# A change to a kernel

A Trainium2 kernel in raw Bass. Each change is traced through the code before it is run; then its result is given, and at the end why.

## The inputs

From the reference program:

~~~python
D_MODEL = 1024
BATCH = 1
SEQ = 512
DEPTH = 2
GRID_W = 64
CTX_LEN = 256
Q_BLOCK = 128
WINDOW = 128
ROPE_BASE = 10000.0
EPS = 1e-6
NEG_INF = -1e30
MLA_HEADS = 8
MLA_NOPE = 64
MLA_ROPE = 32
MLA_V = 64
MLA_Q_RANK = 256
MLA_KV_RANK = 256
GQA_HEADS = 8
GQA_KV_HEADS = 2
GQA_DIM = 64
WIN_HEADS = 8
WIN_KV_HEADS = 2
WIN_DIM = 64
CONV_CH = 512
CONV_K = 3
AB_MIX = MLA_HEADS * MLA_V + GQA_HEADS * GQA_DIM
AB_SPLIT = (MLA_Q_RANK, MLA_KV_RANK, MLA_ROPE,
            GQA_HEADS * GQA_DIM, GQA_KV_HEADS * GQA_DIM, GQA_KV_HEADS * GQA_DIM,
            AB_MIX)
AB_IN = sum(AB_SPLIT)
CD_MIX = WIN_HEADS * WIN_DIM + CONV_CH
CD_SPLIT = (WIN_HEADS * WIN_DIM, WIN_KV_HEADS * WIN_DIM, WIN_KV_HEADS * WIN_DIM,
            CONV_CH, CONV_CH, CONV_CH, CD_MIX)
CD_IN = sum(CD_SPLIT)
PLE_DIM = 256
HEAD_DIM = 128
MIX_WIDTH = D_MODEL
N_HEADS_A = MIX_WIDTH // (2 * HEAD_DIM)
A_QK_DIM = HEAD_DIM // 2
A_V_DIM = HEAD_DIM
N_HEADS_B = MIX_WIDTH // (2 * HEAD_DIM)
QBLK = 128
def setup_inputs(seed=0):
    out = dict(first_inputs(seed))
    for name, value in second_inputs(seed + 1).items():
        if name != "x":
            out[name + "_2"] = value
    return out
def setup_inputs(seed=0):
    import zlib
    import numpy as np
    out = dict(_drawn_inputs(seed))
    spreads = {}
    factors = {'mla_cq_gain': 8.0,
     'mla_ckv_gain': 3.149,
     'mla_q_gain': 8.0,
     'mla_k_gain': 8.0,
     'gqa_q_gain': 8.0,
     'gqa_k_gain': 8.0,
     'win_q_gain': 8.0,
     'win_k_gain': 8.0,
     'win_sink': 8.0,
     'norm_g_2': 5.91,
     'b_forget_2': 8.0,
     'qn_a_2': 8.0,
     'kn_a_2': 8.0,
     'qn_b_2': 8.0,
     'kn_b_2': 8.0,
     'lam_q1_2': 8.0,
     'lam_k1_2': 8.0,
     'lam_q2_2': 2.894,
     'subln_g_2': 8.0,
     'qn_c_2': 8.0,
     'kn_c_2': 8.0}
    for name, (base, spread) in spreads.items():
        noise = np.random.default_rng([zlib.crc32(name.encode()), seed]).standard_normal(out[name].shape)
        drawn = base * np.exp(spread * noise) if base else spread * noise
        out[name] = jnp.asarray(drawn.astype(out[name].dtype))
    for name, factor in factors.items():
        out[name] = (out[name] * factor).astype(out[name].dtype)
    return out
~~~

## The kernel

This version passes the check below. Parts that the changes do not touch are left out, as marked.

~~~python
import math
from contextlib import ExitStack
import numpy as np
import concourse.bass as bass
from concourse import mybir
F32 = mybir.dt.float32
F32R = mybir.dt.float32r
I32 = mybir.dt.int32
ACT = mybir.ActivationFunctionType
ALU = mybir.AluOpType
AX = mybir.AxisListType
P = 128
D = 1024
KT = D // P
NX, NC = 4, 2
NT = NX + NC
XT = list(range(NX))
CT = list(range(NX, NT))
ALL = XT + CT
CW = 512
RAW, SPL = 3, 2
# ... lines 22 to 54 left out
    sel = np.zeros((P, 2))
# ... lines 56 to 60 left out
        self.chunks, self.units, self.splits = [], [], 0
    def chunk(self, name, w, tiles, lhs, evac, split=True, form="row", kts=KT, slabs=2):
# ... lines 63 to 71 left out
def build(nc, io, out, known):
# ... lines 73 to 79 left out
    def to(name, key, by=1):
        s = sem(name)
        counts[name] += by
        assert (name, key) not in noted, (name, key)
        noted[name, key] = counts[name]
        return s, by
    def at(name, key):
        if known is None:
            return sem(name), 1
        return sem(name), known[name, key]
    with ctx:
        def sb(name, shape, dt=F32):
            return ctx.enter_context(nc.sbuf_tensor(name, shape, dt))
        def same_place(*tensors):
            sizes, made = [], []
            for group in tensors:
                inner = ExitStack()
                made.append([inner.enter_context(nc.sbuf_tensor(n, s, d)) for n, s, d in group])
                inner.close()
                sizes.append(sum(4 * math.prod(s[1:]) for _, s, _ in group))
            ctx.enter_context(nc.sbuf_tensor(tensors[0][0][0] + "_place", [P, max(sizes) // 4], F32))
            return [t for group in made for t in group]
        ident = sb("ident", [P, P])
# ... lines 103 to 107 left out
        mod_b = sb("mod_b", [P, 2, 24])
        modc = sb("modc", [P, 2, 24, 2])
# ... lines 110 to 116 left out
        sel = sb("sel", [P, 2])
        silu_pad = sb("silu_pad", [P, KT, 32])
# ... lines 119 to 128 left out
        row_ssq = sb("row_ssq", [P, 2, 8])
        row_rstd = sb("row_rstd", [P, 8])
# ... lines 131 to 138 left out
        ang, turns, mod_row = same_place([("ang", [P, NX, 24], F32), ("turns", [P, NX, 24], F32)], [("mod_row", [P, P], F32)])
        rx = sb("rx", [P, NT, D])
        rz = sb("rz", [P, NT, D])
        gate = sb("gate", [P, 2, D])
# ... lines 143 to 151 stand in the diff
            [("kTg", [P, 2, NT * P], F32R), ("qTl", [P, 2, NT * P], F32R), ("kTl", [P, 2, NT * P], F32R)],
            [("beside_hi", [P, KT, NT * P], F32), ("k_beside", [P, KT, NT * P], F32)],
            [("kTw", [P, KT, NT * P], F32R)])
# ... lines 155 to 170 stand in the diff
        colb, colc = buf6, buf3
        colh = cq[:, :, :].rearrange("p t n -> p (t n)")[:, 0:NX * CW].rearrange("p (c n) -> p c n", c=NX)
        colz = rz[:, 0:NX, CW:D]
        psum = ctx.enter_context(nc.psum_tensor("psum", [P, 8, 512], F32))
        psum_flat = psum[:, :, :].rearrange("p b n -> p (b n)")
        tri, ones = gate[:, 1, 0:P], gate[:, 1, P:2 * P]
        def raw_of(u):
            s_, w_ = u["id"] % RAW, u["chunk"]["width"]
# ... lines 179 to 202 left out
        ST = {}
        def stage(name, items):
            ST[name] = [plan.chunk(f"{name}{i}" if len(items) < 10 else f"{name}_{i}", *it[0], **it[1]) for i, it in enumerate(items)]
        def mod_stage(name, parts):
            stage(name, [((io["mod_w"][i][:, m * P:(m + 1) * P], [0], "silu_c", ("dve", "mod")),
# ... lines 208 to 215 stand in the diff
        wuq, wukv = io["mla_w_uq"][0], io["mla_w_ukv"][0]
        stage("up", [proj(wuq[:, 0:384], ALL, "cT0", ("act", "mq0"), kts=2), proj(wuq[:, 384:768], ALL, "cT0", ("act", "mq1"), kts=2),
                     proj(wukv[:, 0:512], ALL, "cT2", ("act", "mkv0"), kts=2), proj(wukv[:, 512:1024], ALL, "cT2", ("act", "mkv1"), kts=2)])
        mod_stage("modb", [(0, m) for m in range(16, 24)] + [(1, m) for m in range(24)])
        stage("out1", [proj(wout1[:, a:a + 512], tiles, "hT", ("dve", f"res{a // 512}")) for tiles in (XT, CT) for a in (0, 512)])
# ... lines 221 to 248 left out
                    first_bank += len(c["tiles"])
# ... lines 250 to 252 left out
        for u in plan.units:
# ... lines 254 to 256 left out
            s_ = min(range(slots), key=lambda i: -1 if latest[i] is None else latest[i]["split"])
# ... lines 258 to 280 left out
        def modulation_of(i, k, t):
            s_ = int(t in CT)
# ... lines 283 to 298 left out
        turns_at = {
# ... lines 300 to 304 left out
            ("out3", 1, 2): [("g3", 0, 2)], ("out3", 1, 3): [("g3", 2, 4)],
            ("sig3", 0, 1): [("g3", 4, 6)], ("sig3", 0, 2): [("g3", 6, 8)],
            ("in4", 0, -1): [("h4", 0, 4)], ("in4", 0, 1): [("h4", 4, 6)], ("in4", 0, 2): [("h4", 6, 8)],
            ("out4", 0, 3): [("p4", 0, 2)],
# ... lines 309 to 315 stand in the diff
            turns_at["out1", 0, u] = [("m1", 2 * u + 2, 2 * u + 4, XT)]
            turns_at["out1", 1, u] = [("m1", 2 * u + 2, 2 * u + 4, CT)]
        del turns_at["in2", 0, 2]
# ... lines 319 to 329 left out
        def groups_of(name, k0, k1, tiles=None):
            return [(k, g) for k in range(k0, k1) for g in turn[name]["groups"] if tiles is None or g == tiles]
# ... lines 332 to 334 left out
        for name in turn:
            for k in range(turn[name]["slabs"]):
                n_ = len(turn[name]["groups"])
                early = any(where[2] == -1 and item[0] == name and item[1] <= k < item[2]
                            for where, items in turns_at.items() for item in items)
                for i, g in enumerate(turn[name]["groups"]):
# ... lines 341 to 347 stand in the diff
        def units_of(name):
            if name in ("gqa", "mla"):
                return [(h, t) for h in range(8) for t in (0, 4, 1, 5, 2, 3)]
# ... lines 351 to 432 left out
        def preps_of(name):
            out_, d = [], (P if name in STACKED else DK[name])
            qT, kT, _, _ = temps(name)
# ... lines 436 to 469 left out
        def parts_of(name, p_):
            key, _, _, tiles, dst, d = p_
# ... lines 472 to 482 left out
            return ("heads_copied_v" if p_[0] in [q_[0] for q_ in prep_times(name)[-1]] else "heads_copied", (name, p_[0]))
        BEFORE = {"gqa": {("up", 2): (0, 2), ("up", 3): (2, 4)}, "win": {("in2", 5): (0, 2), ("in2", 6): (2, 3)},
                  "diff": {("in3", 7): (0, 1), ("in3", 8): (1, 2)}, "odd": {("in4", 6): (0, 1), ("in4", 7): (1, 2)}}
# ... lines 486 to 491 stand in the diff
            return [(name, p_) for name, where in BEFORE.items() if place in where
                    for p_ in prep_times(name)[-1][slice(*where[place])]]
        def next_heads(name, j):
# ... lines 495 to 527 left out
        def rope_parts(kind, view, t):
            if kind == "grid64":
                v = view.rearrange("p h (b s x) -> p h b s x", b=2, s=2)
                c_, s_ = grid64[:, 0, t], grid64[:, 1, t]
            elif kind == "grid32":
                v = view[:, :, 64:96].rearrange("p h (b s x) -> p h b s x", b=2, s=2)
                c_, s_ = grid32[:, 0, t], grid32[:, 1, t]
            else:
# ... lines 536 to 539 left out
                s_ = sin2[:, t, a:a + half_].unsqueeze(1)
# ... lines 541 to 544 left out
        def evac_of(cname, t):
            return ("evac_" + CHUNK_OF[cname]["evac"][0], (cname, t))
        def last_unit(name, h):
            return max(j for j, (a, _) in enumerate(units_of(name)) if a == h)
# ... lines 549 to 555 stand in the diff
                kind, h = ("mla", 2 * k + 1) if k < 4 else ("gqa", 2 * (k - 4) + 1)
                return [("mixed", (kind, last_unit(kind, h)))]
            if name == "m2":
                return [("mixed", ("win", last_unit("win", 2 * k + 1)))]
# ... lines 560 to 574 left out
        def ahead_of(name):
            return [u for c in ST[name] for u in c["units"]][:SPL]
# ... lines 577 to 591 left out
        def _(eng):
            def load(dst, src, name, key):
                few = name in ("load_small", "load_c")
                eng.dma_start(dst, src, allow_slow_non_contiguous=few).then_inc(*to(name, key, 16))
            def weights(u):
                c, s = u["chunk"], u["id"] % RAW
                if u["id"] >= RAW:
                    before = plan.units[u["id"] - RAW]
                    if before["split"] is None:
                        eng.wait_ge(*at("unit_used", before["id"]))
                    else:
                        eng.wait_ge(*at("split_lo", before["id"]))
                src = c["w"][u["k0"] * P:(u["k0"] + u["slabs"]) * P, :].rearrange("(k p) n -> p k n", p=P)
                load(raw_of(u), src, f"load_w{s}", u["id"])
# ... lines 606 to 610 left out
            load(cvec[0:8, :], io["c"][0].rearrange("(k p) -> k p", p=P), "load_c", 0)
            load(cvec[8:16, :], io["c_ctx"].rearrange("(k p) -> k p", p=P), "load_c", 1)
            load(ident[:, :], io["k_ident"], "load_c", 2)
# ... lines 614 to 625 stand in the diff
                      (bias_causal[:, :], io["k_bias_causal"]), (bias_window[:, :], io["k_bias_window"]),
                      (freq[:, :], io["k_freq"][0].partition_broadcast(P)),
                      (pos_i[:, :], io["positions_2"][0].rearrange("(t p) -> p t", p=P)),
                      (gain_c[:, 0, :], io["norm_g_2"][0].rearrange("(k p) -> p k", p=P)),
                      (gain_c[:, 1, :], io["norm_g_2"][1].rearrange("(k p) -> p k", p=P)),
# ... lines 631 to 638 stand in the diff
            for c in ST["in1"][1:]:
                for u in c["units"]:
                    weights(u)
# ... lines 642 to 650 left out
            for t in CT:
                eng.wait_ge(*at(*summed("out1", t, 1)))
# ... lines 653 to 680 left out
        def _(eng):
            reader = {}
            def bank_free(b):
                if b in reader:
                    eng.wait_ge(*at(*reader[b]))
            def turn_group(name, k, g):
                b = bank_of[name, k, g[0]]
                for w_ in dict.fromkeys(w_ for t in g for w_ in turn_ready(name, t, k)):
                    eng.wait_ge(*at(*w_))
                bank_free(b)
                for n_, t in enumerate(g):
                    mm = eng.transpose(psum[:, b, n_ * P:(n_ + 1) * P], turn[name]["rows"](t, k), ident[:, :])
                mm.then_inc(*to("turned", (name, k, g[0])))
                reader[b] = ("turn_lo", (name, k, g[0]))
            def product(c, operand_ready, groups_beside):
                hi, lo, slab0 = lhs_of[c["lhs"]]
                w = c["width"]
                for i, u in enumerate(c["units"]):
# ... lines 699 to 701 left out
                    groups, n_tiles = groups_beside(i), len(c["tiles"])
                    for n_, t in enumerate(c["tiles"]):
# ... lines 704 to 707 left out
                        for k in range(2):
# ... lines 709 to 720 left out
                            mm = eng.matmul(dst, a[1], ww[0], start=False, stop=last_)
                        if end:
                            reader[b] = evac_of(c["name"], t)
# ... lines 724 to 729 stand in the diff
                known_slabs = set()
                def operand_ready(slab, tiles):
                    if name == "out2" and slab == 4 and slab not in known_slabs:
                        known_slabs.add(slab)
                        eng.wait_ge(*at("conv", ("lo", 3)))
                    for k in (slab, slab + 1):
                        for g in turn[operand[name]]["groups"]:
                            if (k, g[0]) in known_slabs or (name == "out2" and k >= 4) or not set(g) & set(tiles):
                                continue
                            known_slabs.add((k, g[0]))
                            eng.wait_ge(*at("turn_lo", (operand[name], k, g[0])))
                def groups_at(ci, i):
                    return [(item[0], k, g) for item in turns_at.get((name, ci, i), []) for k, g in groups_of(*item)]
                for ci, c in enumerate(ST[name]):
                    for group in groups_at(ci, -1) if name != "in1" else ():
                        turn_group(*group)
# ... lines 746 to 766 stand in the diff
                bank_free(b)
                w_ = raw_of(u)
                for k in range(KT):
                    q = 32 * (k % 4)
                    mm = eng.matmul(psum[q:q + 32, b, 0:P], silu_pad[:, k, :], w_[:, k, :], start=k < 4, stop=k >= 4)
                mm.then_inc(*to("unit_used", u["id"]))
                reader[b] = ("mod_rows", c["name"])
            def turn_modulation(c):
# ... lines 775 to 777 left out
                eng.matmul(psum[:, b, 0:2], mod_row[:, :], sel[:, :], start=True, stop=True).then_inc(*to("mod_turned", c["name"]))
                reader[b] = evac_of(c["name"], 0)
            def spread_gate(i, s, j):
                eng.wait_ge(*at("evac_dve", (last_of_mod[i]["name"], 0)))
                bank_free(7)
                for k in range(4):
                    col = modc[:, i, 16 + 4 * j + k, s:s + 1].broadcast_to([P, P])
                    mm = eng.matmul(psum[:, 7, k * P:(k + 1) * P], col, ident[:, :], start=True, stop=True)
                mm.then_inc(*to("spread", (i, s, j)))
                reader[7] = ("spread_copied", (i, s, j))
            def keep_clock(n_):
                bank_free(6)
                for _ in range(n_):
                    mm = eng.transpose(psum[:, 6, 0:P], ident[:, :], ident[:, :])
                kept[0] += 1
                mm.then_inc(*to("clock_kept", kept[0]))
            kept = [0]
            def running_sums():
# ... lines 796 to 800 left out
                mm = eng.matmul(psum[:, 7, 16:32], ones, gates, start=True, stop=True)
# ... lines 802 to 811 left out
            def prep(name, p_):
                key, _, rows, tiles, _, d = p_
# ... lines 814 to 821 left out
                for n_, t in enumerate(tiles):
                    mm = eng.transpose(psum[0:m_, b, n_ * P:(n_ + 1) * P], rows(t), ident[:, :])
                mm.then_inc(*to("heads_turned", (name, key)))
                reader[b] = copied(name, p_)
            def attention(name):
# ... lines 827 to 835 left out
                for j in range(n_units + lag + 1):
                    if j < n_units:
# ... lines 838 to 862 left out
                        for a, b, c0 in spans:
# ... lines 864 to 867 left out
                            elif name in PARTED:
                                eng.matmul(dst, q_, ks(a, b), start=True, stop=False)
                                eng.matmul(dst, q_, kTl[0:dk, h % 2, a:b], start=False, stop=False)
                                mm = eng.matmul(dst, qTl[0:dk, h % 2, t * P:(t + 1) * P], ks(a, b), start=False, stop=True)
                            else:
                                mm = eng.matmul(dst, q_, ks(a, b), start=True, stop=name != "fox")
                            if name == "fox":
                                mm = eng.matmul(dst, fq[:, h % 2, t * P:(t + 1) * P], fk[:, h % 2, a:b], start=False, stop=True)
# ... lines 876 to 885 left out
                    if lag <= j < n_units + lag:
# ... lines 887 to 890 left out
                        for b0, b1, bk in ((0, nb0, 4), (nb0, nb, 5)):
# ... lines 892 to 894 left out
                            for b in range(b0, b1):
                                mm = eng.transpose(psum[:, bk, (b - b0) * P:(b - b0 + 1) * P], pr[:, i % 2, b * P:(b + 1) * P], ident[:, :])
                            mm.then_inc(*to("probs_turned", (name, i, int(b0 > 0))))
                            reader[bk] = ("probs_a" if b0 == 0 else "probs_b", (name, i))
                    if lag < j:
# ... lines 900 to 906 left out
                        for n_, b in enumerate(bl):
                            mm = eng.matmul(psum[:, 6, 0:dv], prT[:, i % 2, n_ * P:(n_ + 1) * P], v_rows(name, h, b),
                                            start=n_ == 0, stop=n_ == len(bl) - 1)
                        mm.then_inc(*to("product_v", (name, i)))
# ... lines 911 to 920 left out
            eng.wait_ge(*at("load_c", 3))
            eng.transpose(psum[:, 6, 0:48], mod_b_rows, ident[0:48, 0:48]).then_inc(*to("mod_b_turned", 0))
            eng.wait_ge(*at("silu_c", 0))
# ... lines 924 to 930 stand in the diff
            attention("mla")
            products("out1")
            products("in2")
# ... lines 934 to 947 left out
        def _(eng):
            def split_hi(u):
                w = u["chunk"]["width"]
                eng.wait_ge(*at(f"load_w{u['id'] % RAW}", u["id"]))
                before = slot_before(u)
                if before is not None:
                    eng.wait_ge(*at("product", before))
                eng.activation(hi_of(u)[:, :, 0:w], wraw[:, u["id"] % RAW, :, 0:w], ACT.Copy).then_inc(*to("split_hi", u["id"]))
# ... lines 956 to 979 left out
            def evacuate(c, t, n_):
                b, w, kind = c["banks"][n_], c["width"], c["evac"][1]
                eng.wait_ge(*at("product", (c["name"], t)))
                src, scale = psum[:, b, 0:w], 1.0
                if c["name"][:3] in ("in3", "in4"):
                    scale = row_rstd[:, t:t + 1]
# ... lines 986 to 995 left out
                for n2, (a, b2, dst, fn) in enumerate(parts):
                    key = (c["name"], t) if n2 == len(parts) - 1 else (c["name"], t, n2)
                    eng.activation(dst, src[:, a:b2], fn, scale=scale).then_inc(*to("evac_act", key))
            def ahead(name):
                for u in ahead_of(name):
                    split_hi(u)
            def turn_hi(name, k0, k1, tiles=None):
                tr = turn[name]
                hi, _, s0 = tr["dst"]
                for k, g in groups_of(name, k0, k1, tiles):
                    b = bank_of[name, k, g[0]]
                    if "affine" in tr:
                        eng.wait_ge(*at("turn_affine", (name, k, g[0])))
                    else:
                        eng.wait_ge(*at("turned", (name, k, g[0])))
                    scale = gain_c[:, tr["gain"], k:k + 1] if "gain" in tr else 1.0
                    eng.activation(hi[:, s0 + k, g[0] * P:(g[-1] + 1) * P], psum[:, b, 0:len(g) * P], ACT.Copy, scale=scale)\
                       .then_inc(*to("turn_hi", (name, k, g[0])))
            def products(*names, beside=None, then=None):
                done = ahead_of(names[0])
                flat = [(name, i, n_, u) for name in names for i, c in enumerate(ST[name]) for n_, u in enumerate(c["units"])]
                def evacuations(c):
                    if c["evac"][0] == "act":
# ... lines 1019 to 1024 stand in the diff
                    if u not in done:
                        split_hi(u)
                    if m > 0:
# ... lines 1028 to 1034 stand in the diff
                            prep(*what)
                    if beside is not None:
                        beside((name, i, n_))
                if then is not None:
# ... lines 1039 to 1041 left out
            def prep(name, p_):
                key, _, _, tiles, dst, d = p_
# ... lines 1044 to 1049 left out
            def square_rows(tag, tiles, halves=(0, 1)):
                for j in halves:
                    for t in tiles:
                        for w_ in rows_ready[tag](t, j):
                            eng.wait_ge(*at(*w_))
                        eng.activation(rz[:, t, j * CW:(j + 1) * CW], rx[:, t, j * CW:(j + 1) * CW], ACT.Square,
                                       accum_out=row_ssq[:, j, t:t + 1]).then_inc(*to("row_squares", (tag, j, t)))
            def attention(name):
# ... lines 1058 to 1060 left out
                for j in range(len(units) + lag):
# ... lines 1062 to 1102 left out
                    if name == "win" and r == 5 and 0 <= c < NX:
                        eng.wait_ge(*at("convolved", c))
                        eng.activation(hTh[:, 4 + c, 0:CW], colb[:, c, :], ACT.Copy).then_inc(*to("conv_hi", c))
            def mod_rows(c):
# ... lines 1107 to 1110 left out
                eng.activation(mod_row[:, :], psum[:, c["banks"][0], 0:P], ACT.Copy).then_inc(*to("mod_rows", c["name"]))
            def spread(i, s_, j):
                if (i, j) == (1, 0):
                    for j2 in range(2):
                        eng.wait_ge(*at("evac_dve", (f"out1{j2}", XT[-1])))
                eng.wait_ge(*at("spread", (i, s_, j)))
                eng.activation(gate[:, s_, j * CW:(j + 1) * CW], psum[:, 7, :], ACT.Copy).then_inc(*to("spread_copied", (i, s_, j)))
            eng.wait_ge(*at("load_c", 3))
            eng.activation(silu_tmp, cvec, ACT.Silu).then_inc(*to("silu_c", 0))
            eng.wait_ge(*at("mod_b_turned", 0))
            eng.activation(mod_b[:, :, :].rearrange("p i k -> p (i k)"), psum[:, 6, 0:48], ACT.Copy).then_inc(*to("mod_b_copied", 0))
# ... lines 1122 to 1131 stand in the diff
            loads = [0]
            def tables(where):
                if where == ("up", 2, 0):
                    exp_table()
# ... lines 1136 to 1138 left out
                eng.activation(sin2[:, :, :], turns[:, :, :], ACT.Sin).then_inc(*to("sin", 0))
# ... lines 1140 to 1154 left out
            def log_gates(where):
                if where == ("in3", 0, 3):
                    square_rows("3", XT)
                if where == ("in3", 7, 2):
                    eng.wait_ge(*at("vector", ("fabs",)))
                    eng.activation(fexp[:, :, :], fexp[:, :, :], ACT.Exp, scale=-1.0).then_inc(*to("f_exp", 0))
# ... lines 1161 to 1171 left out
        def _(eng):
            last = [None]
            def note(name, key):
                last[0] = (name, key)
                return to(name, key)
            def after_last():
                if last[0] is not None:
                    eng.wait_ge(*at(*last[0]))
            step = [0]
            def small():
                step[0] += 1
                return note("vector", ("step", step[0]))
            def first_guess(y, x):
                eng.tensor_scalar(y.bitcast(I32), x.bitcast(I32), -0.5, float(0x5F3759DF), ALU.mult, ALU.add).then_inc(*small())
            def refine(y, x, n_, name=None):
                t_ = newton[:, 0:n_]
# ... lines 1188 to 1199 left out
            def norm_stats(name, tiles):
                view, h, d, _, _, _ = norms[name]
# ... lines 1202 to 1213 left out
            def norm_scale(name, t, i):
                view, h, d, g, _, _ = norms[name]
# ... lines 1216 to 1223 left out
            def norm_rope(name, t):
                view, h, d, _, _, kind = norms[name]
                if kind is None or t not in XT:
                    return
                x1, x2, c_, s_ = rope_parts(kind, view(t), t)
                _, _, nb, hf = x1.shape
# ... lines 1230 to 1241 left out
                eng.tensor_tensor(x2, x2, t2, ALU.add).then_inc(*note("vector", ("normed", name, t)))
            def norm(name, *tiles):
                tiles = tiles or norms[name][4]
                norm_stats(name, tiles)
                for i, t in enumerate(tiles):
                    norm_scale(name, t, i)
# ... lines 1248 to 1254 stand in the diff
                eng.tensor_scalar(row_ssq[:, 0, a:b], row_ssq[:, 0, a:b], 1.0 / D, EPS, ALU.mult, ALU.add).then_inc(*small())
                inverse_root(row_rstd[:, a:b], row_ssq[:, 0, a:b], b - a, ("row_rstd", tag if a == 0 else tag + "c"))
            def scaled_rows(tag, tiles):
                after_last()
                for t in tiles:
                    eng.tensor_scalar(rz[:, t, :], rx[:, t, :], row_rstd[:, t:t + 1], None, ALU.mult)\
                       .then_inc(*note("vector", ("rows", tag, t)))
            def turn_lo(name, k0, k1, tiles=None):
                tr = turn[name]
                hi, lo, s0 = tr["dst"]
                todo = groups_of(name, k0, k1, tiles)
                def affine(k, g):
                    b = bank_of[name, k, g[0]]
                    eng.wait_ge(*at("turned", (name, k, g[0])))
                    sc, sh = tr["affine"](k, g[0])
                    part = psum[:, b, 0:len(g) * P]
                    eng.tensor_scalar(part, part, sc, sh, ALU.mult, ALU.add).then_inc(*note("turn_affine", (name, k, g[0])))
                if "affine" in tr:
                    after_last()
                    affine(*todo[0])
                for n_, (k, g) in enumerate(todo):
                    b = bank_of[name, k, g[0]]
                    if "affine" in tr and n_ + 1 < len(todo):
                        affine(*todo[n_ + 1])
                    cols = slice(g[0] * P, (g[-1] + 1) * P)
                    eng.wait_ge(*at("turn_hi", (name, k, g[0])))
                    out_, x, h_ = lo[:, s0 + k, cols], psum[:, b, 0:len(g) * P], f32(hi[:, s0 + k, cols])
                    if "gain" in tr:
                        eng.scalar_tensor_tensor(out=out_, in0=x, scalar=gain_c[:, tr["gain"], k:k + 1], in1=h_,
                                                 op0=ALU.mult, op1=ALU.subtract).then_inc(*note("turn_lo", (name, k, g[0])))
                    else:
                        eng.tensor_tensor(out_, x, h_, ALU.subtract).then_inc(*note("turn_lo", (name, k, g[0])))
# ... lines 1287 to 1314 left out
            def products(name, ci=None):
                for i, c in enumerate(ST[name]):
                    if ci is not None and i != ci:
                        continue
                    for u in range(-1, len(c["units"])):
                        for tr in turns_at.get((name, i, u), []):
                            turn_lo(*tr)
                    if c["evac"][0] == "dve":
                        for m, t in enumerate(c["tiles"]):
                            evacuate(c, t, m)
# ... lines 1325 to 1354 left out
            def attention(name, beside=lambda j: None):
# ... lines 1356 to 1361 left out
                for j in range(len(units) + lag + 1):
# ... lines 1363 to 1388 left out
                    if lag < j:
# ... lines 1390 to 1400 left out
                        if name == "diff":
                            dst = buf6[:, t, (h // 2) * P:(h // 2 + 1) * P]
                            if h % 2 == 0:
                                eng.tensor_scalar(dst, o, ri, None, ALU.mult).then_inc(*note("mixed", (name, i)))
                            else:
                                eng.scalar_tensor_tensor(out=dst, in0=o, scalar=ri, in1=dst, op0=ALU.mult, op1=ALU.add)\
                                   .then_inc(*note("mixed", (name, i)))
                        else:
                            c0 = {"gqa": 512 + h * 64, "mla": h * 64, "win": h * 64, "fox": 512 + h * P, "odd": h * P}[name]
                            dst = rz[:, t, c0:c0 + DV[name]]
                            eng.scalar_tensor_tensor(out=dst, in0=o, scalar=ri, in1=dst, op0=ALU.mult, op1=ALU.mult)\
                               .then_inc(*note("mixed", (name, i)))
# ... lines 1413 to 1415 left out
                    for what in next_heads(name, j):
                        first_head(*what)
                    beside(j)
# ... lines 1419 to 1432 stand in the diff
            for t in XT:
                eng.tensor_scalar(ang[:, t, :], freq[:, :], pos_f[:, t:t + 1], None, ALU.mult).then_inc(*small())
            after_last()
            eng.tensor_scalar(turns[:, :, :], ang[:, :, :], 1.0 / (2 * math.pi), MAGIC, ALU.mult, ALU.add).then_inc(*small())
            after_last()
            eng.tensor_scalar(turns[:, :, :], turns[:, :, :], MAGIC, None, ALU.subtract).then_inc(*small())
            for part in TWO_PI_PARTS:
                after_last()
                eng.scalar_tensor_tensor(out=ang[:, :, :], in0=turns[:, :, :], scalar=-part, in1=ang[:, :, :],
                                         op0=ALU.mult, op1=ALU.add).then_inc(*small())
            lim = float(np.nextafter(np.float32(math.pi), np.float32(0)))
            after_last()
            eng.tensor_scalar(turns[:, :, :], ang[:, :, :], lim, -lim, ALU.min, ALU.max).then_inc(*small())
            after_last()
            eng.tensor_scalar(ang[:, :, :], ang[:, :, :], math.pi / 2, None, ALU.add).then_inc(*small())
# ... lines 1448 to 1450 left out
            eng.tensor_tensor(ang[:, :, :], ang[:, :, :], cos2[:, :, :], ALU.add).then_inc(*small())
            after_last()
            eng.tensor_scalar(ang[:, :, :], ang[:, :, :], lim, -lim, ALU.min, ALU.max).then_inc(*note("vector", ("cos_arg",)))
            for i in range(2):
                after_last()
                eng.tensor_tensor_reduce(squares[:, 0:64], lamv[:, 2 * i, :], lamv[:, 2 * i + 1, :], 1.0, 0.0, ALU.mult, ALU.add,
                                         lam2[:, i:i + 1]).then_inc(*note("vector", ("lam2", i)))
# ... lines 1458 to 1482 left out
            def reduce_heads(n_, t):
                _, h, d, _, _, _ = norms[n_]
# ... lines 1485 to 1582 left out
            def ahead(name):
                for u in ahead_of(name):
                    split_lo(u)
            last = [None]
            def note(name, key):
                last[0] = (name, key)
                return to(name, key)
            def after_last():
                if last[0] is not None:
                    eng.wait_ge(*at(*last[0]))
            step = [0]
            def small():
                step[0] += 1
                return note("gpsimd", ("step", step[0]))
# ... lines 1597 to 1673 left out
                for t in c["tiles"][::2]:
# ... lines 1675 to 1690 left out
            def products(*names, then=()):
                flat = [(name, i, u) for name in names for i, c in enumerate(ST[name]) for u in c["units"]]
                done, sums = ahead_of(names[0]), []
                for m, (name, i, u) in enumerate(flat):
                    if (name, i, u["k0"]) in REPEAT:
                        repeat_keys(REPEAT[name, i, u["k0"]])
                    if u not in done:
                        split_lo(u)
                    while sums and sums[0][0] <= m:
                        add_rows(*sums.pop(0)[1])
                    if u is u["chunk"]["units"][-1] and name in ("out1", "out2", "ple3", "ple4") and sums_on_gpsimd(name, u["chunk"]["tiles"][0], i):
                        sums.append((m + 2, (name, u["chunk"], i)))
                for n_, u in enumerate(then):
                    if n_ == 1:
                        while sums:
                            add_rows(*sums.pop(0)[1])
                    split_lo(u)
                for _, what in sums:
                    add_rows(*what)
# ... lines 1710 to 1740 left out
    for _ in range(2):
        nc = bacc.Bacc("TRN2", target_bir_lowering=False, num_devices=1)
        io = {n: nc.dram_tensor(n + "_in", a.shape, mybir.dt.from_np(a.dtype), kind="ExternalInput").ap()
              for n, a in arrays.items()}
# ... lines 1745 to 1748 left out
~~~

## The check

Each version is built for the chip and then run in the instruction-level simulator with its race detector on. The run must end, and the outputs must be finite and agree with the reference within bounds. A version can fail by a data race, a semaphore race, a deadlock, NaN or inf, wrong values, a read of memory that it has not written, or a refusal by the build. The simulator fills memory that was never written with NaN and refuses most reads of bytes that still belong to an earlier tile.

## Change 1, to the kernel above

~~~diff
--- before.py
+++ after.py
@@ -143,9 +143,8 @@
         squares = sb("squares", [P, 768])
         lamv = squares[:, 64:320].rearrange("p (a n) -> p a n", a=4)
         mod_b_rows, cvec, silu_tmp = squares[0:48, 384:512], squares[0:16, 512:640], squares[0:16, 640:768]
-        hTh, hTl, mod_w0, h2h, buf4, h2l, buf5, cTh, cTl, mla_q, k_twice, kTg, qTl, kTl, _, k_beside, kTw = same_place(
+        hTh, hTl, h2h, buf4, h2l, buf5, cTh, cTl, mla_q, k_twice, kTg, qTl, kTl, _, k_beside, kTw = same_place(
             [("hTh", [P, KT, NT * P], F32R), ("hTl", [P, KT, NT * P], F32R)],
-            [("mod_w0", [P, 6, 2048], F32)],
             [("h2h", [P, KT, CW], F32R), ("buf4", [P, NX, CW], F32), ("h2l", [P, KT, CW], F32R), ("buf5", [P, NX, CW], F32)],
             [("cTh", [P, 4, NT * P], F32R), ("cTl", [P, 4, NT * P], F32R), ("mla_q", [P, NT, 768], F32),
              ("k_twice", [P, NT, 2 * P], F32)],
@@ -155,16 +154,17 @@
         wraw = sb("wraw", [P, RAW, 2, CW])
         whi = sb("whi", [P, SPL, 2, CW], F32R)
         wlo = sb("wlo", [P, SPL, 2, CW], F32R)
-        qTh, kTh, pr1, prT1, qT2, kT2, pr2, prT2, fq, fk, qTs, kTs, mod_w6, whi_third, wlo_third = same_place(
+        qTh, kTh, pr1, prT1, qT2, kT2, pr2, prT2, fq, fk, qTs, kTs, mod_w_even, whi_third, wlo_third = same_place(
             [("qTh", [P, 2, NT * P], F32R), ("kTh", [P, 2, NT * P], F32R)] + [(n_, [P, 2, NT * P], F32) for n_ in ("pr1", "prT1")],
             [(n_, [P, 2, NX * P], F32) for n_ in ("qT2", "kT2", "pr2", "prT2")] + [("fq", [2, 2, CW], F32), ("fk", [2, 2, CW], F32)],
             [(n_, [P, 2, NT * P], F32R) for n_ in ("qTs", "kTs")],
-            [("mod_w6", [P, 2, 2048], F32)],
+            [("mod_w_even", [P, KT, CW], F32)],
             [("whi_third", [P, 2, CW], F32R), ("wlo_third", [P, 2, CW], F32R)])
-        cq, gq, kr, buf0, buf1, buf2, pTh, pTl = same_place(
+        cq, gq, kr, buf0, buf1, buf2, pTh, pTl, mod_w_odd = same_place(
             [("cq", [P, NT, CW], F32), ("gq", [P, NT, 768], F32), ("kr", [P, NT, 32], F32)],
             [("buf0", [P, NX, CW], F32), ("buf1", [P, NX, CW], F32), ("buf2", [P, NX, CW], F32)],
-            [("pTh", [P, 2, CW], F32R), ("pTl", [P, 2, CW], F32R)])
+            [("pTh", [P, 2, CW], F32R), ("pTl", [P, 2, CW], F32R)],
+            [("mod_w_odd", [P, KT, CW], F32)])
         mla_k = rx[:, :, :].rearrange("p t n -> p (t n)")[:, 0:NT * 768].rearrange("p (t n) -> p t n", t=NT)
         buf3 = rx[:, NX:NT, :].rearrange("p a b -> p (a b)").rearrange("p (t n) -> p t n", t=NX)
         buf6 = rz[:, NX:NT, :].rearrange("p a b -> p (a b)").rearrange("p (t n) -> p t n", t=NX)
@@ -208,8 +208,8 @@
                           dict(split=False, slabs=KT)) for i, m in parts])
             for c, (i, m) in zip(ST[name], parts):
                 c["layer"], c["tile"], c["banks"] = i, m, [7]
-        def mod_w(k):
-            return mod_w0[:, k, :] if k < 6 else mod_w6[:, k - 6, :]
+        def mod_w(piece):
+            return (mod_w_even, mod_w_odd)[piece % 2]
         def proj(w, tiles, lhs, evac, **k):
             return (w, tiles, lhs, evac), k
         stage("in1", [proj(win1[:, a:b], ALL, "hT", ("act", (a, b))) for a, b in ((0, 512), (512, 1024), (1024, 1536), (1536, 2048), (2048, 2336))])
@@ -309,7 +309,11 @@
             ("out4", 1, 2): [("g4", 0, 2)], ("out4", 1, 3): [("g4", 2, 4)],
             ("sig4", 0, 1): [("g4", 4, 6)], ("sig4", 0, 2): [("g4", 6, 8)],
         }
-        for name, t_ in (("in1", "h1"), ("out1", "m1"), ("in2", "h2"), ("out3", "m3"), ("out4", "m4")):
+        turns_at["in1", 0, -1] = [("h1", 0, 2, XT)]
+        turns_at["in1", 0, 0] = [("h1", 0, 2, CT), ("h1", 2, 4, XT), ("h1", 2, 4, CT)]
+        for u in range(1, 3):
+            turns_at["in1", 0, u] = [("h1", 2 * u + 2, 2 * u + 4, XT), ("h1", 2 * u + 2, 2 * u + 4, CT)]
+        for name, t_ in (("out1", "m1"), ("in2", "h2"), ("out3", "m3"), ("out4", "m4")):
             for u in range(-1 if t_[0] == "h" else 0, 3):
                 turns_at[name, 0, u] = [(t_, 2 * u + 2, 2 * u + 4, XT) if t_ == "h2" else (t_, 2 * u + 2, 2 * u + 4)]
         for u in range(3):
@@ -341,7 +345,7 @@
                     if name[0] == "m" and k < 2:
                         bank_of[name, k, g[0]] = 7
                         continue
-                    if name == "h2":
+                    if name in ("h1", "h2"):
                         bank_of[name, k, g[0]] = 6 + k % 2
                         continue
                     bank_of[name, k, g[0]] = (6, 7, 4, 5)[(k * n_ + i) % 4] if early else 6 + (k * n_ + i) % 2
@@ -486,6 +490,7 @@
         LEADS = {("mla", 40): ("out1", 0), ("mla", 43): ("out1", 1), ("win", 2): ("out2", 0), ("win", 3): ("out2", 1),
                  ("fox", 2): ("out3", 0), ("fox", 3): ("out3", 1), ("odd", 2): ("out4", 0), ("odd", 3): ("out4", 1)}
         BEHIND = {"gqa": "mla", "diff": "fox"}
+        FIRST_PIECES = {("in1", 0, 1): 2, ("in1", 0, 2): 3}
         SQUARES = {("out1", 1, 2): (XT, (0,)), ("out1", 2, 2): (XT, (1,))}
         REPEAT = {("up", 2, 0): "gqa", ("in2", 4, 0): "win"}
         def first_heads(place):
@@ -549,7 +554,7 @@
         def turn_ready(name, t, k):
             half_ = k // 4
             if name in ("h1", "h2"):
-                return [("vector", ("rows", name[1], t))]
+                return [("rows_act" if (name, t) == ("h1", XT[-1]) else "vector", ("rows", name[1], t))]
             if name == "c":
                 return [("vector", ("normed", "cq" if k < 2 else "ckv", t))]
             if name == "m1":
@@ -614,12 +619,23 @@
             load(mod_b_rows, io["mod_b"].rearrange("i (k p) -> (i k) p", p=P), "load_c", 3)
             x_ = io["x"][0].rearrange("(t p) n -> p t n", p=P)
             ctx_ = io["ctx"][0].rearrange("(t p) n -> p t n", p=P)
+            load(sel[:, :], io["k_sel"], "load_sel", 0)
+            def modulation_piece(p):
+                if p >= 2:
+                    eng.wait_ge(*at("first_mod", p - 2))
+                w_ = io["mod_w"][0][:, 0:2 * D].rearrange("(k p) (s n) -> p k s n", p=P, s=2)
+                for h in range(2):
+                    for s_ in range(2):
+                        load(mod_w(p)[:, 4 * h:4 * h + 4, s_ * 2 * P:(s_ + 1) * 2 * P],
+                             w_[:, 4 * h:4 * h + 4, s_, 2 * p * P:(2 * p + 2) * P], f"load_m{h}", (p, s_))
+            first_units = ST["in1"][0]["units"]
+            modulation_piece(0)
             load(rx[:, 0:2, :], x_[:, 0:2, :], "load_x0", 0)
             load(rx[:, 2:4, :], x_[:, 2:4, :], "load_x2", 0)
             load(rx[:, NX:NT, :], ctx_, "load_x4", 0)
-            for k in range(KT):
-                load(mod_w(k), io["mod_w"][0][k * P:(k + 1) * P, 0:2048], f"load_m{k}", 0)
-            load(sel[:, :], io["k_sel"], "load_sel", 0)
+            for p in range(1, 4):
+                weights(first_units[p - 1])
+                modulation_piece(p)
             small = [(gain(n_), io[n_][0].partition_broadcast(P)) for n_ in gain_at if n_ not in ("qn_c_2", "kn_c_2")]
             small += [(grid64[:, :, :, :, :].rearrange("p a b c d -> p (a b c d)"), io["k_grid64"]),
                       (grid32[:, :, :, :, :].rearrange("p a b c d -> p (a b c d)"), io["k_grid32"]),
@@ -631,8 +647,7 @@
                       (conv_w[:, :, :], io["conv_w"][0].rearrange("j (c p) -> p j c", p=P)),
                       (sink[:, :], io["win_sink"][0].partition_broadcast(P))]
             small += [(lamv[:, i, :], io[n_][0].partition_broadcast(P)) for i, n_ in enumerate(("lam_q1_2", "lam_k1_2", "lam_q2_2", "lam_k2_2"))]
-            for u in ST["in1"][0]["units"]:
-                weights(u)
+            weights(first_units[3])
             for i, (dst, src) in enumerate(small):
                 load(dst, src, "load_small", i)
             nsmall[0] = len(small)
@@ -724,6 +739,9 @@
                             mm.then_inc(*to("product", (c["name"], t)))
                         elif n_ == n_tiles - 1:
                             mm.then_inc(*to("product", ("unit", u["id"])))
+                        if c is ST["in1"][0]:
+                            beside_first(i, n_)
+                            continue
                         for group in groups[n_:n_ + 1] if n_ < n_tiles - 1 else groups[n_:]:
                             turn_group(*group)
             def products(name):
@@ -746,21 +764,35 @@
                     for what in first_heads((name, ci)):
                         prep(*what)
                     product(c, operand_ready, lambda i, ci=ci: groups_at(ci, i))
-            def first_modulation():
+            def first_modulation(p):
+                b = 4 if p < 2 else 7
+                bank_free(b)
                 for k in range(KT):
-                    if k == KT - 1:
-                        for group in groups_of("h1", 0, 2):
-                            turn_group("h1", *group)
-                    eng.wait_ge(*at(f"load_m{k}", 0))
+                    if k % 4 == 0:
+                        eng.wait_ge(*at(f"load_m{k // 4}", (p, 1)))
                     for m in range(4):
-                        mm = eng.matmul(psum[32 * m:32 * m + 32, 0, :], silu_pad[:, k, :], mod_w(k)[:, m * CW:(m + 1) * CW],
+                        mm = eng.matmul(psum[32 * m:32 * m + 32, b, 0:P], silu_pad[:, k, :], mod_w(p)[:, k, m * P:(m + 1) * P],
                                         start=k == 0, stop=k == KT - 1)
-                mm.then_inc(*to("first_mod", 0))
-                eng.wait_ge(*at("first_rows", 0))
-                for f in range(4):
-                    mm = eng.transpose(psum[:, 1, f * P:(f + 1) * P], gate[:, 0, f * P:(f + 1) * P], ident[:, :])
-                mm.then_inc(*to("first_turned", 0))
-                reader[0], reader[1] = ("first_rows", 0), ("first_modc", 0)
+                mm.then_inc(*to("first_mod", p))
+                reader[b] = ("first_rows", p)
+            def turn_first(p):
+                b = 5 if p < 2 else 6
+                eng.wait_ge(*at("first_rows", p))
+                bank_free(b)
+                eng.transpose(psum[:, b, 0:P], gate[:, 0, p * P:(p + 1) * P], ident[:, :]).then_inc(*to("first_turned", p))
+                reader[b] = ("first_modc", p)
+            def beside_first(i, n_):
+                turns = [("h1", k, g) for item in turns_at.get(("in1", 0, i), []) for k, g in groups_of(*item)]
+                if i == 0:
+                    places = {1: turns[0:1], 2: turns[1:2], 3: turns[2:3], 4: turns[3:4], 5: turns[4:]}
+                else:
+                    places = {2: turns[0:1], 3: turns[1:2], 4: turns[2:3], 5: turns[3:4]}
+                    if n_ == 0 and i < 3:
+                        first_modulation(i + 1)
+                    if n_ == 1 and i < 3:
+                        turn_first(i + 1)
+                for group in places.get(n_, ()):
+                    turn_group(*group)
             def modulation_unit(c):
                 b, u = c["banks"][0], c["units"][0]
                 eng.wait_ge(*at(f"load_w{u['id'] % RAW}", u["id"]))
@@ -924,7 +956,12 @@
             eng.transpose(psum[:, 7, 0:16], silu_tmp, ident[0:16, 0:16]).then_inc(*to("c_turned", 0))
             reader[6], reader[7] = ("mod_b_copied", 0), ("c_copied", 0)
             eng.wait_ge(*at("c_copied", 0))
-            first_modulation()
+            first_modulation(0)
+            turn_first(0)
+            for group in groups_of("h1", 0, 2, XT):
+                turn_group("h1", *group)
+            first_modulation(1)
+            turn_first(1)
             products("in1")
             products("up")
             attention("gqa")
@@ -1019,6 +1056,8 @@
                         for m, t in enumerate(c["tiles"]):
                             evacuate(c, t, m)
                 def turns(*where):
+                    if where in FIRST_PIECES:
+                        first_rows(FIRST_PIECES[where])
                     for tr in turns_at.get(where, []):
                         turn_hi(*tr)
                 for m, (name, i, n_, u) in enumerate(flat):
@@ -1028,7 +1067,7 @@
                         turns(*flat[m - 1][:3])
                         if n_ == 0:
                             evacuations(flat[m - 1][3]["chunk"])
-                    if i == n_ == 0:
+                    if i == n_ == 0 and name != "in1":
                         turns(name, 0, -1)
                     if n_ == 0:
                         for what in first_heads((name, i)):
@@ -1122,10 +1161,19 @@
             eng.wait_ge(*at("silu_zero", 0))
             eng.wait_ge(*at("c_turned", 0))
             eng.activation(silu_pad[:, :, 0:2], psum[:, 7, 0:16].rearrange("p (s k) -> p k s", s=2), ACT.Copy).then_inc(*to("c_copied", 0))
-            square_rows("1", ALL, (0, 1))
-            eng.wait_ge(*at("first_mod", 0))
-            eng.activation(gate[:, 0, 0:CW], psum[:, 0, :], ACT.Copy).then_inc(*to("first_rows", 0))
-            ahead("in1")
+            def first_rows(p):
+                eng.wait_ge(*at("first_mod", p))
+                eng.activation(gate[:, 0, p * P:(p + 1) * P], psum[:, 4 if p < 2 else 7, 0:P], ACT.Copy).then_inc(*to("first_rows", p))
+            first_rows(0)
+            square_rows("1", XT, (0,))
+            eng.wait_ge(*at("vector", ("row_rstd", "1")))
+            eng.activation(rz[:, XT[-1], :], rx[:, XT[-1], :], ACT.Copy, scale=row_rstd[:, XT[-1]:XT[-1] + 1])\
+               .then_inc(*to("rows_act", ("rows", "1", XT[-1])))
+            split_hi(ahead_of("in1")[0])
+            square_rows("1", CT, (0,))
+            turn_hi("h1", 0, 2, XT)
+            first_rows(1)
+            split_hi(ahead_of("in1")[1])
             def exp_table():
                 loads[0] += 1
                 eng.activation(esink[:, :], sink[:, 0:4], ACT.Exp).then_inc(*to("exp_table", loads[0]))
@@ -1248,7 +1296,7 @@
                     norm_rope(name, t)
             def row_stats(tag, tiles):
                 a, b = tiles[0], tiles[-1] + 1
-                eng.wait_ge(*at("row_squares", (tag, 1, b - 1)))
+                eng.wait_ge(*at("row_squares", (tag, 0 if tag == "1" else 1, b - 1)))
                 after_last()
                 eng.tensor_tensor(row_ssq[:, 0, a:b], row_ssq[:, 0, a:b], row_ssq[:, 1, a:b], ALU.add).then_inc(*small())
                 after_last()
@@ -1419,14 +1467,32 @@
             eng.wait_ge(*at("mod_b_copied", 0))
             for i in range(2):
                 eng.tensor_scalar(mod_b[:, i, 8:16], mod_b[:, i, 8:16], 1.0, None, ALU.add).then_inc(*small())
-            row_stats("1", ALL)
-            scaled_rows("1", ALL)
-            eng.wait_ge(*at("first_turned", 0))
-            eng.tensor_tensor(modc[:, 0, 0:16, :].rearrange("p (m f) s -> p m f s", m=4),
-                              psum[:, 1, :].rearrange("p (f m r) -> p m f r", f=4, m=4)[:, :, :, 0:2],
-                              mod_b[:, 0, 0:16].rearrange("p (m f) -> p m f", m=4).unsqueeze(3).broadcast_to([P, 4, 4, 2]),
-                              ALU.add).then_inc(*note("first_modc", 0))
-            products("in1", 0)
+            def second_halves(tiles):
+                for t in tiles:
+                    eng.wait_ge(*at(f"load_x{t // 2 * 2}", 0))
+                    after_last()
+                    x = rx[:, t, CW:D]
+                    eng.tensor_tensor_reduce(rz[:, t, CW:D], x, x, 1.0, 0.0, ALU.mult, ALU.add, row_ssq[:, 1, t:t + 1]).then_inc(*small())
+            def first_columns(p):
+                eng.wait_ge(*at("first_turned", p))
+                eng.tensor_tensor(modc[:, 0, 0:16, :].rearrange("p (s k) r -> p s k r", s=2)[:, :, 2 * p:2 * p + 2, :],
+                                  psum[:, 5 if p < 2 else 6, 0:P].rearrange("p (s i r) -> p s i r", s=2, i=2)[:, :, :, 0:2],
+                                  mod_b[:, 0, 0:16].rearrange("p (s k) -> p s k", s=2)[:, :, 2 * p:2 * p + 2].unsqueeze(3).broadcast_to([P, 2, 2, 2]),
+                                  ALU.add).then_inc(*note("first_modc", p))
+            first_columns(0)
+            second_halves(XT)
+            row_stats("1", XT)
+            scaled_rows("1", XT[:-1])
+            second_halves(CT)
+            turn_lo("h1", 0, 2, XT)
+            first_columns(1)
+            row_stats("1", CT)
+            scaled_rows("1", CT)
+            for u in range(3):
+                if u > 0:
+                    first_columns(u + 1)
+                for tr in turns_at["in1", 0, u]:
+                    turn_lo(*tr)
             eng.wait_ge(*at("load_small", nsmall[0] - 1))
             eng.tensor_copy(pos_f[:, :], pos_i[:, :]).then_inc(*small())
             after_last()
~~~

### Trace

1. The hunks, in order.
- Places: `mod_w0` and `mod_w6` go. `mod_w_even` enters the `qTh` place and `mod_w_odd` the `cq` place.
- `mod_w(piece)` picks a buffer by parity.
- `turns_at["in1",0,*]` is rewritten, and `h1` banks become `6 + k % 2`.
- `FIRST_PIECES` is added. `turn_ready` points `h1` tile 3 at `rows_act`.
- DMA queue: four pieces on `load_m0`/`load_m1`, interleaved with weight units 0 to 3. `sel` is loaded earlier.
- PE: `beside_first`, `first_modulation(p)` (banks 4, 7), `turn_first(p)` (banks 5, 6), new start order.
- ACT: `first_rows(p)`, squares of half 0 only, row scaling of tile 3, splits interleaved.
- DVE: `row_stats` waits on half 0. `second_halves`, `first_columns(p)` and a new start order follow.

2. Space. `mod_w_even` is 8*512*4 = 16384 B and its place is 4*6144 = 24576 B. `mod_w_odd` is 16384 B and its place is 12288+18432+768 = 31488 B. Neither place grows. The removed `mod_w0` was 49152 B in a place whose `hTh`+`hTl` take 2*24576 = 49152 B, so nothing there depended on it.

3. Does an `in1` evacuation into `cq` overwrite piece 3? `first_modulation(3)` is issued on PE in unit 2, and chunk 0's `product` increments come in unit 3. TensorE matmuls complete in order, so the evacuation's `product` wait covers the read. Whether a third split slot is used during `in1` lies in left-out lines.

4. Piece contents. `w_` splits 2048 columns into s=2 by 1024. Piece p takes 2p*128 to (2p+2)*128 of each s, at buffer column s*256. Block m = 2s+i lands on partitions 32m. After the transpose the columns read as `(s i r)`, and `modc` gets k = 2p+i. For p=3 that is k=6,7. The values match, and `mod_b`'s `(s k)` view agrees. All four quadrants are written, so the 128x128 transpose reads nothing unwritten.

5. PSUM on PE. fm(0) uses bank 4, fm(1) waits `first_rows 0`, and turns 0 and 1 share bank 5 through `first_modc 0`. In unit 1, fm(2) takes bank 7 after `turn_lo(h1,3,CT)`, turn(2) takes bank 6 after `turn_lo(h1,2,CT)`, k=4 takes bank 6 after `first_modc 2`, and k=5 takes bank 7 after `first_rows 2`. Unit 2 repeats this with piece 3. Each `bank_free` names the latest reader.

6. Is there a cycle? DVE `turn_lo("h1",0,2,XT)` needs PE `turned`, which needs rows 0..2 from DVE and `rows_act` from ACT. ACT needs `row_rstd "1"`, which comes earlier on DVE. `first_rows(1)` follows ACT's `turn_hi`. PE reaches fm(1) after two turns. For unit 1, ACT's `split_hi(2)` needs product of unit 0, which is incremented before that unit's last turns. Then `turns(in1,0,1)` runs `first_rows(2)`, the one PE waits for at n_=1. No cycle is visible. CT groups of slabs 0 and 1 are turned at n_=1,2 of unit 0, before tile 4. Whether `operand_ready` is called per tile is left out.

7. Rows. ACT squares write `rz[:, t, 0:512]`, while `second_halves` writes columns 512 on and `row_ssq[:, 1, t]`: disjoint. ACT's scaling of tile 3 waits on `row_rstd`, which follows both. DVE's scaling follows `row_squares (1,0,3)`, so ACT's earlier squares are ordered too.

8. DMA semaphores. `load_m0` gets 16 from each of (0,0),(0,1),(1,0),(1,1) and so on. PE waits for (0,1) = 32. `modulation_piece(1)` has no wait (`if p >= 2`), so pieces 0 and 1 may be in flight together. The Trainium skill's DMA page says two in-flight DMAs on one semaphore can fill the count before the earlier one has landed, and completion is not FIFO per issuing engine. Likewise the wait for 64 can be met by piece 2, which is released after `first_mod 0` only. The old code had one semaphore per `load_m{k}`. This is a genuine semaphore hazard. Whether the detector orders same-queue DMAs is not shown.

9. DVE's first instructions. After `mod_b_copied`, the loop writes `mod_b[:, i, 8:16]` for i=0,1, each with `then_inc(*small())`. Formerly `row_stats("1", ALL)` followed, and its `after_last()` waited on step 2 before any read of `mod_b`. Now the next call is `first_columns(0)`, which only does `eng.wait_ge(*at("first_turned", 0))` and then reads `mod_b[:, 0, 0:16]` through `[:, :, 0:2]`, that is columns 0,1,8,9. Columns 8,9 were just written by the i=0 add.

10. Does `first_turned 0` order that write indirectly? It comes from PE after `first_rows 0` (ACT), which follows `first_mod 0` (PE) and the mod loads and `c_copied`. None of these waits on the two DVE steps. `mod_b_copied` precedes the adds. `small()` only increments. So no semaphore orders write and read.

11. Is same-engine order enough? The VectorE page of the Trainium skill says the DRAIN does not make a same-engine read-after-write safe, and that a semaphore is needed. It also notes that one intervening DVE op removed the stale read when measured. The i=1 add is such an op, so values may be right, yet no wait orders the accesses. The kernel's `after_last()` between dependent steps is the discipline broken here. Pieces 1 to 3 are covered: `turn_lo` or `second_halves` has waited on later steps by then.

12. Other DVE reads. `second_halves` calls `after_last()`, so `first_modc 0` is waited for before the affines read `modc`. `scaled_rows` and `row_stats` wait too. Legality of `first_columns`: one PSUM input, SBUF output, up to four dims, as before.

13. Ranking. The `mod_b` read is unordered on every schedule, and it executes soon after piece 0. Piece 1's increments sit behind the x, ctx and first weight loads on the queue, so the second hazard (step 8) probably shows later and depends on how DMAs are ordered. The forecast is a data race on `mod_b` between the DVE add and `first_columns(0)`, with a semaphore race on `load_m0`/`load_m1` as the runner-up.

Verdict before the run: it fails with a data race (chance of passing: 9 in 100).

### Result

The version failed with a semaphore race.

~~~text
SemaphoreRace: PE (I-562) waits for semaphore $102 load_m0 >= 32, which can be met by SP (I-57) (incremented it to 16), SP (I-58) (incremented it to 32) and also by SP (I-65) (incremented it to 48), SP (I-66) (incremented it to 64): on hardware the wait may pass after either.
~~~

## Trying a fix

Step 8 found it: the wait for load_m0 >= 32 counts I-57 and I-58, piece 0, while piece 1's I-65 and I-66 are ordered after neither. Each parity needs its own pair of semaphores; load_m1 has the same slip. The unordered mod_b read of step 9 needs a wait too.

~~~diff
--- before.py
+++ after.py
@@ -628,5 +628,5 @@
                     for s_ in range(2):
                         load(mod_w(p)[:, 4 * h:4 * h + 4, s_ * 2 * P:(s_ + 1) * 2 * P],
-                             w_[:, 4 * h:4 * h + 4, s_, 2 * p * P:(2 * p + 2) * P], f"load_m{h}", (p, s_))
+                             w_[:, 4 * h:4 * h + 4, s_, 2 * p * P:(2 * p + 2) * P], f"load_m{2 * (p % 2) + h}", (p, s_))
             first_units = ST["in1"][0]["units"]
             modulation_piece(0)
@@ -770,5 +770,5 @@
                 for k in range(KT):
                     if k % 4 == 0:
-                        eng.wait_ge(*at(f"load_m{k // 4}", (p, 1)))
+                        eng.wait_ge(*at(f"load_m{2 * (p % 2) + k // 4}", (p, 1)))
                     for m in range(4):
                         mm = eng.matmul(psum[32 * m:32 * m + 32, b, 0:P], silu_pad[:, k, :], mod_w(p)[:, k, m * P:(m + 1) * P],
@@ -1480,4 +1480,5 @@
                                   mod_b[:, 0, 0:16].rearrange("p (s k) -> p s k", s=2)[:, :, 2 * p:2 * p + 2].unsqueeze(3).broadcast_to([P, 2, 2, 2]),
                                   ALU.add).then_inc(*note("first_modc", p))
+            after_last()
             first_columns(0)
             second_halves(XT)
~~~

Pieces 0 and 2 now count on load_m0 and load_m1, pieces 1 and 3 on load_m2 and load_m3. Piece p+2 waits for first_mod p, which follows both waits on piece p, so its increments come after them. The added after_last() waits for the mod_b adds and closes no cycle. The names are fewer than the former eight. What remains is a fault hidden by this one, chiefly in left-out code that uses the qTh or cq places during in1. Chance of passing: 77 in 100.

The patched version passed the check.

The pass confirms that separating the parities removes the race on `load_m0`, and `load_m1` was mended alike; the patched version was not run on a chip. The patch cures the fault and keeps the overlap of the loads: pieces 0 and 1 may still be in flight together. The added `after_last()` closes the order that step 9 found missing in the printed code, but no run tested that hunk alone, so its need is not proven.

## Why change 1 failed

Step 8 takes from the DMA page of the Trainium skill that two DMAs in flight on one semaphore can fill a count early. The rule behind the message is this: where a wait counts the increments of DMA loads, an increment outside its count is safe only when it is ordered after the wait or after the increments that the wait counted. Before the change `f"load_m{k}", 0` gave each semaphore one load, so there was no later increment to fill its count. A chip could multiply by bytes of `mod_w_even` that have not landed (not run).

The trace in hindsight. Step 8 found the cause, with the right values 32 and 64. Step 13 then set it second, because "Piece 1's increments sit behind the x, ctx and first weight loads on the queue". Queue position orders issue, not completion across engines, as the page cited in step 8 says.

Step 8 is also right about the wait for 64, which the message does not name. Piece 2's increments come after `first_mod 0`, and PE raises that only after its waits for 32 have counted piece 0. So they are no danger to the wait for 32, but they are ordered neither after piece 1's increments nor after the wait for 64. With one pair of semaphores per parity, that same order through `first_mod` makes the reuse by piece p+2 safe.

The ranking also ignored program order. PE passes the `load_m0` wait inside `first_modulation(0)`, and only then can `turn_first(0)` increment `first_turned`, on which DVE waits before the `mod_b` read. The suspect wait comes upstream of the suspect read.

The missing order of steps 9 to 11 stands in the printed code, but the message does not show it, and no run tried it without its mend. The patched version supplies it: `after_last()` before `first_columns(0)` waits for the second `mod_b` add, and that count also requires the first.

To carry over. When DMA loads are cut into pieces that keep one semaphore name, check whether a later piece can be issued before the wait on the earlier one has passed, and, if it can, whether its increments are ordered after all those that the wait counts. Distance on the queue does not close that gap.
